# A change to a kernel

A Trainium2 kernel in Tile. Each change is traced through the code before it is run; then its result is given, and at the end why.

## The inputs

From the reference program:

~~~python
D_MODEL = 1024
BATCH = 1
SEQ = 1024
DEPTH = 1
DEC_BATCH = 8
DEC_SEQ = 4
PAST_LEN = 2048
PAGE_SIZE = 128
D_CONV = 512
CONV_WIDTH = 31
HEAD_DIM = 64
HEADS_PER_GROUP = 4
GROUPS = ((128, 1), (512, 4), (2048, 16))
N_ATT_HEADS = HEADS_PER_GROUP * len(GROUPS)
D_ATT = N_ATT_HEADS * HEAD_DIM
D_ATT_OUT = HEADS_PER_GROUP * HEAD_DIM
D_FF = ((8 * D_MODEL + 3 * 256 - 1) // (3 * 256)) * 256
D_PLE = 256
BLK = 128
N_IN = 2 * D_CONV + 3 * D_ATT + 2 * D_MODEL
EPS = 1e-6
NEG_INF = -1e30
kernel_name = "hybrid_conformer_dilated_attn_decode_step"
_first_inputs = setup_inputs
_narrow_inputs = setup_inputs
~~~

The reference program's inputs, by name, type and shape:

~~~text
x_prompt: float32 [1, 1024, 1024]
x_sample: float32 [8, 4, 1024]
state_conv: float32 [1, 8, 30, 512]
cache_kv_g0: float32 [1, 8, 128, 2, 4, 64]
cache_kv_g1: float32 [1, 8, 512, 2, 4, 64]
cache_kv_g2: float32 [1, 8, 2048, 2, 4, 64]
p_prompt: float32 [1, 1, 1024, 256]
p_sample: float32 [1, 8, 4, 256]
g_mix: float32 [1, 1024]
w_in: float32 [1, 1024, 5376]
w_dw: float32 [1, 31, 512]
b_dw: float32 [1, 512]
ln_g: float32 [1, 512]
ln_b: float32 [1, 512]
w_conv_out: float32 [1, 512, 1024]
w_att_out: float32 [1, 256, 1024]
w_out: float32 [1, 1024, 1024]
g_ffn: float32 [1, 1024]
w_ffn_gate: float32 [1, 1024, 2816]
w_ffn_up: float32 [1, 1024, 2816]
w_ffn_down: float32 [1, 2816, 1024]
g_ple: float32 [1, 1024]
w_ple_gate: float32 [1, 1024, 1024]
w_ple: float32 [1, 256, 1024]
g_final: float32 [1024]
~~~

## The kernel

This version passes the check below. Parts that the changes do not touch are left out, as marked.

~~~python
import math
from collections import deque
from contextlib import ExitStack
import concourse.bass as bass
import concourse.tile as tile
from concourse import mybir
from concourse._compat import with_exitstack
F32 = mybir.dt.float32
F32R = mybir.dt.float32r
I32 = mybir.dt.int32
AF = mybir.ActivationFunctionType
OP = mybir.AluOpType
AX = mybir.AxisListType.X
PSUM = bass.MemoryType.PSUM
DRAM = bass.MemoryType.DRAM
D = 1024
DC = 512
TP = 1024
T = 1056
NCH = 3
C = 352
CP = (352, 352, 320)
KD = 8
FT = 22
F_CHUNKS = (6, 6, 5, 5)
EPS = 1e-6
NEG = -1e30
DIL = (1, 4, 16)
NB = (8, 8, 8)
SOFF = (0, 132, 261, 390)
V_MIX, V_FFN, V_PLE, V_FIN, V_BDW, V_LNG, V_LNB, V_WDW = 0, 8, 16, 24, 32, 36, 40, 44
V_N = V_WDW + 4 * 31
PRIO = 300
Q = 264
NS = 2
KEPT = (2, 3, 4, 5, 6)
@with_exitstack
def hybrid_layer(ctx: ExitStack, tc: tile.TileContext, I, O):
    nc = tc.nc
    te, ve, ac, gp, sy = nc.tensor, nc.vector, nc.scalar, nc.gpsimd, nc.sync
    def pool(name, **kw):
        return tc.tile_pool(name=name, bufs=1, reuse_waits="tile", **kw)
    consts = ctx.enter_context(pool("consts"))
    dram = ctx.enter_context(tc.tile_pool(name="dram", bufs=1, space=DRAM))
    wp = ctx.enter_context(pool("w"))
    hs_ = ExitStack()
    hp = hs_.enter_context(pool("h"))
    psx = ctx.enter_context(tc.tile_pool(name="psx", bufs=2, space=PSUM, reuse_waits="tile"))
    ident = consts.tile([128, 128], F32, name="ident")
    ones = consts.tile([128, 128], F32, name="ones")
    vec = consts.tile([128, V_N], F32, name="vec")
    ve.memset(ones, 1.0)
    def vcol(i):
        return vec[:, i:i + 1]
# ... lines 55 to 59 left out
    for i in range(FT):
        order += [(I["w_fg"][i], 8, "pair"), (I["w_fu"][i], 8, "pair")]
    for fc, nf in enumerate(F_CHUNKS):
        order += [(I["w_fd"][fc, i, :, :nf], nf) for i in range(8)]
    order += [(I["w_pg"][i], 8) + ("kept",) * (i in KEPT) for i in range(8)]
    order += [(I["w_pg"][i], 8) for i in range(7) if i not in KEPT]
    order = deque(order)
    staged, ready = deque(), deque()
    keep = [None]
    last_act = [None]
    def stage():
        if order:
            src, n, *kind = order.popleft()
            st = wp.tile([128, 8, 128], F32, name="wst", tag="wst", bufs=2)
            sy.dma_start(st[:, :n, :], src)
            staged.append((st, n, *kind))
    def prepare():
        if staged and "pair" not in staged[0]:
            st, n, *kind = staged.popleft()
            p, b = (keep[0], len(KEPT)) if kind else (wp, 2)
            hi = p.tile([128, 8, 128], F32R, name="whi", tag="whi", bufs=b)
            lo = p.tile([128, 8, 128], F32R, name="wlo", tag="wlo", bufs=b)
            with tc.high_priority(offset=PRIO):
                last_act[0] = ac.activation(hi[:, :n, :], st[:, :n, :], AF.Copy)
                ve.tensor_tensor(lo[:, :n, :], st[:, :n, :], hi[:, :n, :].bitcast(F32), op=OP.subtract)
            ready.append((hi, lo))
            stage()
    def slab():
        if not ready:
            prepare()
        w = ready.popleft()
        prepare()
        return w
    def mm3(ps, w, ks, rhs):
        hi, lo = w
        n = len(ks)
        for i, (k, (rh, rl)) in enumerate(zip(ks, rhs)):
            te.matmul(ps, hi[:, k, :], rh, start=(i == 0), stop=False)
            te.matmul(ps, hi[:, k, :], rl, start=False, stop=False)
            te.matmul(ps, lo[:, k, :], rh, start=False, stop=(i == n - 1))
    STEPS = ("M1", "M5", "M6", "M3", "M7", "M2", "M4")
    def pair_parts(px, n_pairs):
        tags = ((wp, "whi"), (wp, "wlo"), (px, "wx"))
        count = [0]
        def part(x, k):
            p, tag = tags[count[0] % 3]
            count[0] += 1
            t = p.tile([128, 2, k, 128], F32R, name="wq", tag=tag, bufs=2)
            last_act[0] = ac.activation(t[:, 0], x, AF.Copy)
            ve.tensor_tensor(t[:, 1], x, t[:, 0].bitcast(F32), op=OP.subtract)
            return t
        def total(a, b, op, k):
            t = px.tile([128, k, 128], F32, name="ws", tag="ws", bufs=3)
            ve.tensor_tensor(t, a, b, op=op)
            return t
# ... lines 115 to 120 left out
            def s1_():
                sums[1] = total(a21, a22, OP.add, k)
                return part(sums[1], k)
            yield s1_
            def s2_():
                sums[2] = total(sums[1], a11, OP.subtract, k)
                return part(sums[2], k)
# ... lines 128 to 131 left out
            def last():
                t = part(a22, k)
                stage()
                stage()
                return t
            yield last
    class Parts:
        def __init__(self, px, n_pairs, ahead=5):
            self.it, self.ahead, self.made = pair_parts(px, n_pairs), ahead, deque()
        def make(self):
            with tc.high_priority(offset=PRIO):
                f = next(self.it, None)
                if f:
                    self.made.append(f())
        def next(self):
            while len(self.made) <= self.ahead:
                n = len(self.made)
                self.make()
                if len(self.made) == n:
                    break
            return self.made.popleft()
    def mm_part(ps, w, h, start, k):
        for i in range(k):
            te.matmul(ps, w[:, 0, i], h[:, 0, i], start=start and i == 0, stop=False, skip_group_check=True)
            te.matmul(ps, w[:, 0, i], h[:, 1, i], start=False, stop=False, skip_group_check=True)
            te.matmul(ps, w[:, 1, i], h[:, 0, i], start=False, stop=i == k - 1, skip_group_check=True)
    def split(hi, lo, x):
        ac.activation(hi, x, AF.Copy)
        ve.tensor_tensor(lo, x, hi.bitcast(F32), op=OP.subtract)
    def split_gain(hi, lo, x, g):
        ac.activation(hi, x, AF.Copy, scale=g)
        ve.scalar_tensor_tensor(lo, x, g, hi.bitcast(F32), op0=OP.mult, op1=OP.subtract)
    copies = deque()
    def pace(n=1):
        for _ in range(n):
            if copies and last_act[0] is not None:
                dst, src = copies.popleft()
                with tc.issue_after(last_act[0].ins):
                    ac.dma_start(dst, src)
    for nm, rows in (("kg1", 128), ("vg1", 128), ("kg2", 128), ("vg2", 128)):
        for q in range(4):
            copies.append((O["o_" + nm][32 * q:32 * q + 32], I[nm][32 * q:32 * q + 32, 1:, :]))
    for nm in ("kg0", "vg0"):
        copies.append((O["o_" + nm], I[nm][0:32, 4:, :]))
    for b in range(8):
        for q in range(4):
            copies.append((O["o_rest2"][b, 32 * q:32 * q + 32], I["rest2"][b, 32 * q:32 * q + 32]))
    bg, bga = deque(), deque()
    def pump(n, q=None):
        q = bg if q is None else q
        for _ in range(n):
            if q:
                q.popleft()()
    def misc():
        return psx.tile([128, 512], F32, name="misc", tag="misc")
    J3 = (0, 128, 224)
    def rstd_cols(p, sqs, n=float(D)):
        w = 3 * len(sqs)
        ps = misc()
        for i, sq in enumerate(sqs):
            sq = sq if isinstance(sq, list) else [sq]
            for j, o in enumerate(J3):
                for n_, s_ in enumerate(sq):
                    te.matmul(ps[:, 3 * i + j:3 * i + j + 1], s_[:, o:o + 128], ones[:, 0:1],
                              start=n_ == 0, stop=n_ == len(sq) - 1)
        t = p.tile([128, 3, 9], F32, name="nv", tag="nv", bufs=2)
# ... lines 198 to 200 left out
        ve.tensor_scalar(yi, v.bitcast(I32), 1, None, op0=OP.logical_shift_right)
# ... lines 202 to 207 left out
    def rstd_rows(cols, i=0):
        ps = misc()
        for j, o in enumerate(J3):
            te.transpose(ps[:, o:o + 128], cols[:, 3 * i + j:3 * i + j + 1].to_broadcast([128, 128]), ident)
        return ps[:, :C]
    def rstd(p, sq):
        return rstd_rows(rstd_cols(p, [sq]))
    def new_h():
        hi = hp.tile([128, KD, C], F32R, name="hhi", tag="hhi", bufs=3)
        lo = hp.tile([128, KD, C], F32R, name="hlo", tag="hlo", bufs=3)
        return hi, lo
    hT = [None] * NCH
    def pairs(t, n=KD):
        hi, lo = t
        return [(hi[:, k, :], lo[:, k, :]) for k in range(n)]
    ple_d = dram.tile([128, KD, T], F32, name="pled")
    gc_d = [dram.tile([128, T], F32, name=f"gcd{m}") for m in range(KD)]
    ga_d = [dram.tile([128, 2, T], F32, name=f"gad{m}") for m in range(KD)]
    x_d = [dram.tile([128, T], F32, name=f"xd{m}") for m in range(KD)]
    mid_d = [dram.tile([128, T], F32, name=f"midd{f}") for f in range(FT)]
    c_d = [dram.tile([128, 4, C], F32, name=f"cd{c}") for c in range(NCH)]
    scr = [dram.tile([3, 32, 256], F32, name=f"scr{g}") for g in range(3)]
    evs = ExitStack()
    ev = evs.enter_context(pool("ev"))
    def et_tile():
        return ev.tile([128, T], F32, name="et", tag="et", bufs=2)
    p1 = ExitStack()
    mm1 = p1.enter_context(tc.tile_pool(name="mm1", bufs=6, space=PSUM, reuse_waits="tile"))
    def mmtile(p):
        return p.tile([128, 512], F32, name="mm", tag="mm")
    p0 = ExitStack()
    xp = p0.enter_context(pool("x"))
    pin = xp.tile([128, NCH, 2, C], F32, name="pin")
    phl = xp.tile([128, 2, NCH, 2, C], F32R, name="phl")
# ... lines 242 to 244 left out
    for c in range(NCH):
        x = xp.tile([128, KD, C], F32, name="x", tag="x", bufs=3)
        xt.append(x)
    def load_x(c):
        for q in range(4):
            sy.dma_start(xt[c][:, 2 * q:2 * q + 2], I["x"][c, :, 2 * q:2 * q + 2])
    load_x(0)
    sy.dma_start(vec, I["vec"])
    sy.dma_start(ident, I["ident"])
    for c in range(1, NCH):
        sy.dma_start(pin[:, c], I["p"][c])
    stage()
    load_x(1)
    load_x(2)
    split(phl[:, 0, 0], phl[:, 1, 0], pin[:, 0])
    wple = slab()
    def squares(c):
        x = xt[c]
        sqs = []
        for q in range(4):
            sq = xp.tile([128, 2, C], F32, name="sq", tag="sq", bufs=8)
            ac.activation(sq, x[:, 2 * q:2 * q + 2], AF.Square)
            sqs.append(sq)
        if c == 0:
            for q in range(1, 4):
                ve.tensor_tensor(sqs[0], sqs[0], sqs[q], op=OP.add)
        else:
            gp.tensor_tensor(sqs[0], sqs[0], sqs[1], op=OP.add)
            ve.tensor_tensor(sqs[2], sqs[2], sqs[3], op=OP.add)
            ve.tensor_tensor(sqs[0], sqs[0], sqs[2], op=OP.add)
# ... lines 275 to 277 left out
    def scale(c, r):
        x = xt[c]
        hT[c] = hi, lo = new_h()
        for k in range(KD):
            ve.scalar_tensor_tensor(x[:, k], x[:, k], vcol(V_MIX + k), r, op0=OP.mult, op1=OP.mult)
            ac.activation(hi[:, k], x[:, k], AF.Copy)
            (gp if k % 2 else ve).tensor_tensor(lo[:, k], x[:, k], hi[:, k].bitcast(F32), op=OP.subtract)
    def ple_tiles(m0, w):
        ets = [xp.tile([128, T], F32, name="pe", tag="pe", bufs=5) for _ in range(4)]
        for c in range(NCH):
            for m in range(4):
                ps = mmtile(mm1)
                mm3(ps[:, :C], w, [2 * m, 2 * m + 1],
                    [(phl[:, 0, c, k], phl[:, 1, c, k]) for k in range(2)])
                ac.activation(ets[m][:, c * C:(c + 1) * C], ps[:, :C], AF.Copy)
        for m in range(4):
            sy.dma_start(ple_d[:, m0 + m], ets[m])
    with tc.high_priority(offset=PRIO):
        cols = [rstd_cols(xp, [squares(0)]), rstd_cols(xp, [squares(c) for c in (1, 2)])]
        scale(0, rstd_rows(cols[0]))
# ... lines 298 to 301 left out
    with tc.high_priority(offset=PRIO):
# ... lines 303 to 306 left out
    def proj(evac, psp):
        w = slab()
        for c in range(NCH):
            ps = mmtile(psp)
            mm3(ps[:, :C], w, range(KD), pairs(hT[c]))
            with tc.high_priority(offset=PRIO):
                evac(c, ps)
        if psp is mm1:
            pace(1)
    cv = ExitStack()
    up = cv.enter_context(pool("u"))
    acc = up.tile([128, 4, T], F32, name="acc")
    U = up.tile([128, 4, 30 + TP], F32, name="U")
    Us = up.tile([128, 4, 8, 34], F32, name="Us")
    win = up.tile([128, 32, 31], F32, name="win")
    ve.memset(U[:, :, 0:30], 0.0)
    sy.dma_start(Us, I["state"])
    def conv_ops(ct):
        w0 = V_WDW + 31 * ct
        def first():
            ve.tensor_scalar(acc[:, ct, :TP], U[:, ct, :TP], vcol(w0), vcol(V_BDW + ct),
                             op0=OP.mult, op1=OP.add)
        bg.append(first)
        def tap(j):
            def f():
                ve.scalar_tensor_tensor(acc[:, ct, :TP], U[:, ct, j:j + TP], vcol(w0 + j),
                                        acc[:, ct, :TP], op0=OP.mult, op1=OP.add)
            return f
        for j in range(1, 31):
            bg.append(tap(j))
        def samp():
            u = Us[:, ct]
            src = bass.AP(tensor=u.tensor, offset=u.offset, ap=[u.ap[0], [34, 8], [1, 4], [1, 31]])
            wv = vec[:, w0:w0 + 31]
            wb = wv[:, None, :].to_broadcast([128, 32, 31]).rearrange("p (b n) j -> p b n j", n=4)
            w4 = win.rearrange("p (b n) j -> p b n j", n=4)
            ve.tensor_tensor(w4, src, wb, op=OP.mult)
        def samp2():
            so = acc[:, ct, TP:].rearrange("p (n b) -> p b n", b=8)
            w4 = win.rearrange("p (b n) j -> p b n j", n=4)
            ve.tensor_reduce(so, w4, axis=AX, op=OP.add)
            ve.tensor_scalar(acc[:, ct, TP:], acc[:, ct, TP:], vcol(V_BDW + ct), None, op0=OP.add)
        bg.append(samp)
        bg.append(samp2)
    def layer_norm():
        s2s = []
        for c in range(NCH):
            a = acc[:, :, c * C:(c + 1) * C]
            t = up.tile([128, 2, C], F32, name="lt", tag="lt", bufs=2)
            ve.tensor_tensor(t, a[:, :2], a[:, 2:], op=OP.add)
            ve.tensor_tensor(t[:, 0], t[:, 0], t[:, 1], op=OP.add)
            ps = misc()
            te.matmul(ps[:, :C], ones, t[:, 0], start=True, stop=True)
            s2 = up.tile([128, C], F32, name="ls", tag="ls", bufs=3)
            for k in range(4):
# ... lines 362 to 364 left out
                else:
                    q = up.tile([128, C], F32, name="lq", tag="lq", bufs=2)
                    ac.activation(q, a[:, k], AF.Square)
                    ve.tensor_tensor(s2, s2, q, op=OP.add)
            s2s.append(s2)
        cols = rstd_cols(up, s2s, float(DC))
        for c in range(NCH):
# ... lines 372 to 377 left out
    for ct in range(4):
        sig = et_tile()
        proj(lambda c, ps: ac.activation(sig[:, c * C:(c + 1) * C], ps[:, :C], AF.Sigmoid), mm1)
        def glu(c, ps):
            n = CP[c]
            ve.tensor_tensor(U[:, ct, 30 + c * C:30 + c * C + n], ps[:, :n], sig[:, c * C:c * C + n],
                             op=OP.mult)
            if n < C:
                ve.tensor_tensor(Us[:, ct, :, 30:34].rearrange("p b n -> p n b"),
                                 ps[:, n:C].rearrange("p (n b) -> p n b", b=8),
                                 sig[:, TP:].rearrange("p (n b) -> p n b", b=8), op=OP.mult)
        proj(glu, mm1)
        conv_ops(ct)
    sy.dma_start(O["o_convp"], U[:, :, TP:TP + 30])
    sy.dma_start(O["o_convs"], Us)
    for dst in gc_d + [d[:, 0] for d in ga_d]:
        et = et_tile()
        proj(lambda c, ps: ac.activation(et[:, c * C:(c + 1) * C], ps[:, :C], AF.Sigmoid), mm1)
        sy.dma_start(dst, et)
    pump(1000)
    with tc.high_priority():
        layer_norm()
# ... lines 400 to 403 left out
    ohi = op_.tile([128, 2, T], F32R, name="ohi")
    olo = op_.tile([128, 2, T], F32R, name="olo")
    sp = os_.enter_context(pool("samp", side="right"))
    p2 = ExitStack()
    ap_ = p2.enter_context(pool("att"))
    psm = p2.enter_context(tc.tile_pool(name="mm2", bufs=2, space=PSUM, reuse_waits="tile"))
    pss = p2.enter_context(tc.tile_pool(name="ps_s", bufs=2, space=PSUM, reuse_waits="tile"))
    psn = p2.enter_context(tc.tile_pool(name="ps_n", bufs=1, space=PSUM, reuse_waits="tile"))
    ap_.tile([128, 3, 8, 2], F32, name="mcol", tag="mcol", bufs=2)
    for nm, sh, b in ([(f"vt{g}", [128, 8, 2, 65], 1) for g in range(3)] +
                      [("pt", [128, 512], 2), ("bcot", [128, 2, 512], 2), ("negm", [128, 3, 8, 2], 1),
                       ("rl", [128, 8], 2), ("S2", [128, 2, 1024], 1), ("S1", [128, 2, 1536], 1),
                       ("mrow", [2, TP], 1), ("bias", [128, 2, 256], 1)] +
                      [(nm, [128, T], 1) for nm in "qkv"] + [("S0", [128, 2, 1920], 1)]):
        ap_.tile(sh, F32, name=nm, tag=nm, bufs=b)
    CK = 8
    oacc = sp.tile([128, 3, 64], F32, name="oacc")
    sv = sp.tile([128, 8, 3], F32, name="sv")
    def sample_ops(g):
        n_new = 4 if g == 0 else 1
        nk = 128 + n_new
        st = {}
        def load():
            st["s"] = sp.tile([128, 132], F32, name="sc", tag="sc", bufs=1)
            st["b"] = sp.tile([128, 132], F32, name="sbias", tag="sbias", bufs=1)
            sy.dma_start(st["b"][:, :nk], I["sbias"][:, SOFF[g]:SOFF[g + 1]])
            st["q"] = a = sp.tile([128, 64], F32, name="sq", tag="sq", bufs=2)
            sy.dma_start(a, scr[g][0].rearrange("t (h d) -> (t h) d", d=64))
            for i, nm in ((1, "k"), (2, "v")):
                st[nm] = b = sp.tile([128, 4, 64], F32, name="sn" + nm, tag="sn" + nm, bufs=1)
                if g == 0:
                    for j in range(4):
                        sy.dma_start(b[32 * j:32 * j + 32],
                                     scr[g][i].rearrange("(n b) (h d) -> (b h) n d", n=4, d=64))
                else:
                    sy.dma_start(b[:, 0], scr[g][i].rearrange("t (h d) -> (t h) d", d=64))
        def k_part(kt, off, n):
            gp.tensor_tensor(kt, kt, st["q"][:, None, :].to_broadcast([128, n, 64]), op=OP.mult)
            ve.tensor_reduce(st["s"][:, off:off + n], kt, axis=AX, op=OP.add)
        def smax():
            s = st["s"][:, :nk]
            ve.tensor_tensor(s, s, st["b"][:, :nk], op=OP.add)
            ve.tensor_reduce(sv[:, 0, g:g + 1], s, axis=AX, op=OP.max)
            ve.tensor_scalar(sv[:, 1, g:g + 1], sv[:, 0, g:g + 1], -1.0, None, op0=OP.mult)
            ac.activation(s, s, AF.Exp, bias=sv[:, 1, g:g + 1], accum_out=sv[:, 2, g:g + 1])
        def v_part(vt, off, n):
            gp.tensor_tensor(vt, vt, st["s"][:, off:off + n, None].to_broadcast([128, n, 64]), op=OP.mult)
            if not st.get("o"):
                ve.tensor_reduce(oacc[:, g], vt.rearrange("p n d -> p d n"), axis=AX, op=OP.add)
                st["o"] = True
                return
            if n > 1:
                pr = sp.tile([128, 64], F32, name="pr", tag="pr", bufs=2)
                ve.tensor_reduce(pr, vt.rearrange("p n d -> p d n"), axis=AX, op=OP.add)
            else:
                pr = vt[:, 0]
            ve.tensor_tensor(oacc[:, g], oacc[:, g], pr, op=OP.add)
        def steps(nm, part):
            for i in range(0, 128, CK):
                def f(i=i):
                    kt = sp.tile([128, CK, 64], F32, name="kt", tag="kt", bufs=4)
                    sy.dma_start(kt, I[f"{nm}g{g}"][:, i:i + CK, :])
                    part(kt, i, CK)
                bg.append(f)
            bg.append(lambda: part(st[nm][:, :n_new], 128, n_new))
        bg.append(load)
        steps("k", k_part)
        bg.append(smax)
        steps("v", v_part)
    def sample_out():
        ve.tensor_reduce(sv[:, 3, 0:1], sv[:, 0], axis=AX, op=OP.max)
        ve.tensor_scalar(sv[:, 3, 1:2], sv[:, 3, 0:1], -1.0, None, op0=OP.mult)
        ac.activation(sv[:, 4], sv[:, 0], AF.Exp, bias=sv[:, 3, 1:2])
        ve.tensor_tensor(sv[:, 5], sv[:, 4], sv[:, 2], op=OP.mult)
        ve.tensor_reduce(sv[:, 6, 0:1], sv[:, 5], axis=AX, op=OP.add)
        ve.reciprocal(sv[:, 6, 1:2], sv[:, 6, 0:1])
        ve.tensor_scalar(sv[:, 7], sv[:, 4], sv[:, 6, 1:2], None, op0=OP.mult)
        ve.tensor_scalar(oacc[:, 0], oacc[:, 0], sv[:, 7, 0:1], None, op0=OP.mult)
        for g in (1, 2):
            ve.scalar_tensor_tensor(oacc[:, 0], oacc[:, g], sv[:, 7, g:g + 1], oacc[:, 0],
                                    op0=OP.mult, op1=OP.add)
        ps = misc()
        te.transpose(ps[:64, :128], oacc[:, 0], ident)
        so = sp.tile([128, 2, 32], F32, name="so")
        src = ps[:64, :128].rearrange("d (t h) -> d h t", h=4)
        for e in range(2):
            ve.tensor_copy(so[64 * e:64 * e + 64], src[:, e::2, :])
        split(ohi[:, :, TP:], olo[:, :, TP:], so)
    def group_view(t, g):
        return t[:, :TP].rearrange("p (r u) -> p u r", r=DIL[g])
    def evac_group(t, g, c, ps, i):
        d, n = DIL[g], CP[c]
        def cp(out, src):
            if i == 3:
                ve.tensor_copy(out, src)
            else:
                ac.activation(out, src, AF.Copy, scale=0.125 if i == 0 else 1.0)
        if d == 1:
            cp(t[:, c * C:(c + 1) * C], ps[:, :C])
            return
        u0, un = c * C // d, n // d
        cp(group_view(t, g)[:, u0:u0 + un, :], ps[:, :n].rearrange("p (u r) -> p u r", r=d))
        if n < C:
            cp(t[:, TP:], ps[:, n:C])
    def blocks(g):
        if g == 0:
            return [(128 * b, 128 * max(b - 1, 0), 256 if b else 128, 0 if b else 128) for b in range(8)]
        if g == 1:
            return [(256 * r + 128 * ub, 256 * r, 128 + 128 * ub, 128 - 128 * ub)
                    for r in range(4) for ub in range(2)]
        return [(128 * j, 128 * j, 128, 0) for j in range(8)]
    BL = [blocks(g) for g in range(3)]
    SW = [sum(b[2] for b in BL[g]) for g in range(3)]
    def softmax_ops(pair, S, VT, mcol):
        st = {}
        def rows(g, hf):
            def f():
                if "row" not in st:
                    st["row"] = ap_.tile([2, TP], F32, name="mrow", tag="mrow", bufs=1)
                mrow = st["row"]
                ps = misc()
                for b in range(4):
                    te.transpose(ps[0:2, 128 * b:128 * b + 128], mcol[:, g, 4 * hf + b, :], ident)
                if g == 0:
                    ve.tensor_copy(mrow[:, 512 * hf:512 * hf + 512], ps[0:2, :])
                    return
                d = DIL[g]
                nat = mrow.rearrange("e (u r) -> e u r", r=d)[:, :, d // 2 * hf:d // 2 * (hf + 1)]
                ve.tensor_tensor(nat, nat, ps[0:2, :].rearrange("e (r u) -> e u r", r=d // 2), op=OP.max)
            return f
        def back():
            mrow = st["row"]
            mrow2 = ap_.tile([128, 2, 512], F32, name="mrow2", tag="bcot", bufs=2)[0:2].rearrange(
                "e a b -> e (a b)")
            ve.tensor_copy(mrow2.rearrange("e (r u) -> e r u", r=16),
                           mrow.rearrange("e (u r) -> e r u", r=16))
            ps = misc()
            for g in range(3):
                for b in range(8):
                    if g == 0:
                        src = mrow[:, 128 * b:128 * b + 128]
                    elif g == 1:
                        r, ub = b // 2, b % 2
                        src = mrow.rearrange("e (u r) -> e r u", r=4)[:, r, 128 * ub:128 * ub + 128]
                    else:
                        src = mrow2[:, 128 * b:128 * b + 128]
                    i = 2 * (8 * g + b)
                    te.transpose(ps[:, i:i + 2], src, ident[0:2, 0:2])
            st["neg"] = ap_.tile([128, 3, 8, 2], F32, name="negm", tag="negm", bufs=1)
            ve.tensor_scalar(st["neg"].rearrange("p g b e -> p (g b e)"), ps[:, :48], -1.0, None,
                             op0=OP.mult)
        ops = [rows(g, hf) for g in range(3) for hf in range(2)] + [back]
        for e in range(2):
            hd = {}
            def begin(hd=hd):
                hd["N"] = [psn.tile([128, 512], F32, name=f"N{i}", tag=f"N{i}") for i in range(2)]
                hd["started"] = [False, False]
            def pv(hd, bank, out, vk, p):
                te.matmul(out, vk, p, start=not hd["started"][bank], stop=False, skip_group_check=True)
                hd["started"][bank] = True
# ... lines 564 to 570 left out
            def part_op(i0, e=e, hd=hd, todo=todo):
                def f():
                    if i0 == 0:
                        begin(hd)
                    part = todo[i0:i0 + 4]
                    Nb = hd["N"]
                    ps = pss.tile([128, 512], F32, name="ps_s", tag="ps_s")
                    for i, (g, b, kb, so, head, off, nk) in enumerate(part):
                        if head:
                            sb = S[g][:, e, off:off + nk]
                            ac.activation(sb, sb, AF.Exp, bias=st["neg"][:, g, b, e:e + 1])
                    for i, (g, b, kb, so, head, off, nk) in enumerate(part):
                        te.transpose(ps[:, 128 * i:128 * i + 128], S[g][:, e, so:so + 128], ident)
                    pt = ap_.tile([128, 512], F32, name="pt", tag="pt", bufs=2)
                    n = 128 * len(part)
                    if pair or (i0 // 4) % 2:
                        ac.activation(pt[:, :n], ps[:, :n], AF.Copy)
                    else:
                        ve.tensor_copy(pt[:, :n], ps[:, :n])
                    for i, (g, b, kb, so, head, off, nk) in enumerate(part):
                        p = pt[:, 128 * i:128 * i + 128]
                        vk = VT[g][:, kb, e, :]
                        if g == 0:
                            pv(hd, b // 4, Nb[b // 4][:65, 128 * (b % 4):128 * (b % 4) + 128], vk, p)
                        elif g == 1:
                            r, ub = b // 2, b % 2
                            pv(hd, ub, Nb[ub][:65].rearrange("p (u r) -> p r u", r=4)[:, r, :], vk, p)
                        else:
                            for hf in range(2):
                                pv(hd, hf,
                                   Nb[hf][:65].rearrange("p (u r) -> p r u", r=16)[:, 2 * b:2 * b + 2, :],
                                   vk, p.rearrange("k (r u) -> k r u", r=2)[:, :, 32 * hf:32 * hf + 32])
                return f
            ops += [part_op(i0) for i0 in range(0, len(todo), 4)]
            def recip(e=e, hd=hd):
                t = ap_.tile([128, 2, 512], F32, name="lrow", tag="bcot", bufs=2)
                ps = misc()
                for hf in range(2):
                    ac.activation(t[64:65, hf], hd["N"][hf][64:65, :], AF.Copy)
                for b in range(8):
                    te.transpose(ps[:, b:b + 1], t[64:65, b // 4, 128 * (b % 4):128 * (b % 4) + 128],
                                 ident[64:65, 64:65])
                hd["rl"] = ap_.tile([128, 8], F32, name="rl", tag="rl", bufs=2)
                ve.reciprocal(hd["rl"], ps[:, :8])
            def fin(hf, e=e, hd=hd):
                def f():
                    t = ap_.tile([128, 2, 512], F32, name="bcot", tag="bcot", bufs=2)
                    ps = misc()
                    for b in range(4):
                        te.transpose(ps[:64, 128 * b:128 * b + 128],
                                     hd["rl"][:, 4 * hf + b:4 * hf + b + 1].to_broadcast([128, 64]), ident)
                    ac.activation(t[:64, 0], ps[:64, :], AF.Copy)
                    h = slice(64 * e, 64 * e + 64)
                    ve.tensor_tensor(t[h, 1], hd["N"][hf][:64, :], t[:64, 0], op=OP.mult)
                    s = slice(512 * hf, 512 * hf + 512)
                    split(ohi[h, pair, s], olo[h, pair, s], t[h, 1])
                return f
            ops += [recip, fin(0), fin(1)]
        bga.extend(ops)
    for pair in range(2):
        S, VT = [], []
        mcol = ap_.tile([128, 3, 8, 2], F32, name="mcol", tag="mcol", bufs=2)
        for g in range(3):
            bt = ap_.tile([128, 2, 256 if g < 2 else 128], F32, name="bias", tag="bias", bufs=1)
            sy.dma_start(bt, I[f"bias{g}"][pair])
            qkv = []
            for i, nm in enumerate("qkv"):
                t = ap_.tile([128, T], F32, name=nm, tag=nm, bufs=1)
                qkv.append(t)
                proj(lambda c, ps: evac_group(t, g, c, ps, i), psm)
                if i == 1:
                    q, k = qkv
                    s = ap_.tile([128, 2, SW[g]], F32, name=f"S{g}", tag=f"S{g}", bufs=1)
                    S.append(s)
                    off = 0
                    for b0 in range(0, 8, 2):
                        pss2 = [pss.tile([128, 2, 256], F32, name="ps_s", tag="ps_s") for e in range(2)]
                        for b in (b0, b0 + 1):
                            q0, k0, nk, _ = BL[g][b]
                            for e in range(2):
                                h = slice(64 * e, 64 * e + 64)
                                te.matmul(pss2[e][:, b - b0, :nk], q[h, q0:q0 + 128], k[h, k0:k0 + nk],
                                          start=True, stop=True)
                        for b in (b0, b0 + 1):
                            q0, k0, nk, o = BL[g][b]
                            for e in range(2):
                                ve.tensor_tensor_reduce(out=s[:, e, off:off + nk], in0=pss2[e][:, b - b0, :nk],
                                                        in1=bt[:, e, o:o + nk], scale=1.0, scalar=-3e38,
                                                        op0=OP.add, op1=OP.max,
                                                        accum_out=mcol[:, g, b, e:e + 1])
                            off += nk
            v = qkv[2]
            for i, t in ((0, k), (1, v)):
                if g == 0:
                    sy.dma_start(O["o_p0"][i, pair], t[:, 896:1024])
                elif g == 1:
                    sy.dma_start(O["o_p1"][i, pair],
                                 t[:, :TP].rearrange("p (r u) -> p r u", r=4)[:, :, 128:])
                else:
                    sy.dma_start(O["o_p2"][i, pair], t[:, :TP])
            vt = ap_.tile([128, 8, 2, 65], F32, name=f"vt{g}", tag=f"vt{g}", bufs=1)
            VT.append(vt)
            ve.memset(vt[:, :, :, 64:65], 1.0)
            for b0 in range(0, 8, 4):
                ps = misc()
                for b in range(4):
                    te.transpose(ps[:, 128 * b:128 * b + 128],
                                 v[:, 128 * (b0 + b):128 * (b0 + b) + 128], ident)
                for e in range(2):
                    ac.activation(vt[:, b0:b0 + 4, e, :64],
                                  ps.rearrange("p (b e d) -> p b e d", b=4, e=2)[:, :, e, :], AF.Copy)
            ps = misc()
            for i in range(3):
                te.transpose(ps[0:32, 128 * i:128 * i + 128], qkv[i][:, TP:], ident)
            st = ap_.tile([32, 3, 128], F32, name="stok", tag="bcot", bufs=2)
            ac.activation(st, ps[0:32, :384].rearrange("p (i f) -> p i f", i=3), AF.Copy)
            sy.dma_start(scr[g][:, :, 128 * pair:128 * pair + 128].rearrange("i t f -> t i f"), st)
            sy.dma_start(O["o_new"][g, :, :, 128 * pair:128 * pair + 128].rearrange("i t f -> t i f"),
                         st[:, 1:, :])
        softmax_ops(pair, S, VT, mcol)
        pump(1000, bga)
    cT = []
    for c in range(NCH):
        hi, lo = new_h()
        for q in range(2):
            et = et_tile()
            e2 = et[:, :2 * C].rearrange("p (k t) -> p k t", k=2)
            sy.dma_start(e2, c_d[c][:, 2 * q:2 * q + 2])
            split(hi[:, 2 * q:2 * q + 2], lo[:, 2 * q:2 * q + 2], e2)
        cT.append((hi, lo))
    for m in range(KD):
        if m % 2 == 0:
            w = slab()
        et = et_tile()
        sy.dma_start(et, gc_d[m])
        for c in range(NCH):
            s = slice(c * C, (c + 1) * C)
            ps = mmtile(psm)
            mm3(ps[:, :C], w, range(4 * (m % 2), 4 * (m % 2) + 4), pairs(cT[c], 4))
            ve.tensor_tensor(et[:, s], ps[:, :C], et[:, s], op=OP.mult)
        sy.dma_start(ga_d[m][:, 1], et)
    for g in range(3):
        sample_ops(g)
    bg.append(sample_out)
    pump(len(bg))
    p2.close()
    evs.close()
    mm = ctx.enter_context(tc.tile_pool(name="mm3", bufs=6, space=PSUM, reuse_waits="tile"))
    ga_dma = [None]
    def ga_load(c, m):
        s = slice(c * C, (c + 1) * C)
        t = lp.tile([128, 2, C], F32, name="ga", tag="ga", bufs=6)
        ga_dma[0] = sy.dma_start(t, ga_d[m][:, :, s])
        return t
    sqa = [None] * NCH
    def cs_(c):
        return slice(c * C, (c + 1) * C)
    def accum_sq(p, c, m, end=False, at=None, into=None):
        x = x1[:, m if at is None else at, cs_(c)]
        if m == 0:
            sqa[c] = p.tile([128, C], F32, name="sqa", tag="sqa", bufs=3) if into is None else into
            ac.activation(sqa[c], x, AF.Square)
        else:
            t = p.tile([128, C], F32, name="sqt", tag="sqt", bufs=2)
            ac.activation(t, x, AF.Square)
            if end:
                sqa[c] = [sqa[c], t]
            else:
                ve.tensor_tensor(sqa[c], sqa[c], t, op=OP.add)
    def to_input(p, c, m, gain, into):
        accum_sq(p, c, m, into=into)
        hi, lo = hT[c]
        split_gain(hi[:, m], lo[:, m], x1[:, m, cs_(c)], vcol(gain + m))
    def norm_done(p, cs):
        cols = rstd_cols(p, [sqa[c] for c in cs])
        for i, c in enumerate(cs):
            ac.activation(rT[:, cs_(c)], rstd_rows(cols, i), AF.Copy)
    mix0 = ExitStack()
    lm = mix0.enter_context(pool("mix0"))
    mixes = [(lm.tile([128, KD, C], F32R, name="mh"), lm.tile([128, KD, C], F32R, name="ml")),
             new_h(), new_h()]
    late = ExitStack()
    lp = late.enter_context(pool("late"))
    ga_next = ga_load(0, 0)
    for m in range(KD):
        if m % 4 == 0:
            w = slab()
        for c in range(NCH):
            s = slice(c * C, (c + 1) * C)
            ga = ga_next if c + m == 0 else ga_load(c, m)
            ps = mmtile(mm)
            mm3(ps[:, :C], w, [2 * (m % 4), 2 * (m % 4) + 1],
                [(ohi[:, k, s], olo[:, k, s]) for k in range(2)])
            ve.tensor_tensor(ga[:, 0], ps[:, :C], ga[:, 0], op=OP.mult)
            gp.tensor_tensor(ga[:, 0], ga[:, 0], ga[:, 1], op=OP.add)
            split(mixes[c][0][:, m], mixes[c][1][:, m], ga[:, 0])
    os_.close()
    late.close()
    xp1 = ctx.enter_context(pool("x1", side="right"))
    x1 = xp1.tile([128, KD, T], F32, name="x1")
    rT = xp1.tile([128, T], F32, name="r")
# ... lines 772 to 774 left out
    KH = KD // 2
    B = {}
    def blk(s, k, t):
        o = (2 * s + t) * Q
        return x1[:, KH * k:KH * k + KH, o:o + Q]
    def put(j, s, x):
        split(B[j, s][:, 0], B[j, s][:, 1], x)
    def room(steps):
        for j in steps:
            for s in range(NS):
                B[j, s] = fh.tile([128, 2, KH, Q], F32R, name="hq", tag="hq", bufs=NS * len(steps))
    room(("M1", "M5"))
    def sets(m, t):
        return x1[:, m].rearrange("p (s t q) -> p s t q", s=NS, t=2)[:, :, t]
    lq = ExitStack()
    lp = lq.enter_context(pool("lateq"))
    def x_load(m):
        for c in (1, 2, 0):
            with tc.issue_after(ga_dma[0].ins):
                sy.dma_start(x1[:, m:m + 2, cs_(c)], I["x"][c, :, m:m + 2])
# ... lines 795 to 832 left out
        ve.tensor_tensor(blk(s, 1, 0), blk(s, 1, 0), blk(s, 0, 0), op=OP.subtract)
        put("M4", s, blk(s, 1, 0))
    for f in range(FT):
        X, V, Z, G, U = ({} for _ in range(5))
        for j in STEPS:
            w = parts.next()
            for s in range(NS):
# ... lines 840 to 848 left out
                if j == "M1":
                    G[s] = fe.tile([128, 2, Q], F32, name="fg", tag="fg", bufs=3)
                    ac.activation(G[s][:, 0], bank, AF.Copy)
                elif j == "M5":
                    U[s] = fe.tile([128, Q], F32, name="fu", tag="fu", bufs=3)
# ... lines 854 to 883 left out
    msts = [msp.tile([128, T], F32, name=f"mst{i}") for i in range(3)]
    fp = fs.enter_context(pool("ffn", side="right"))
    rooms = [fp.tile([128, 2, T], F32R, name=f"mid{i}") for i in range(max(F_CHUNKS) + 1)]
    nfc = len(F_CHUNKS)
    mids = deque()
    def mid_load(f):
        st, mid = msts[f % len(msts)], rooms[-1 - f % len(rooms)]
        sy.dma_start(st, mid_d[f])
        with tc.high_priority(offset=2 * PRIO):
            split(mid[:, 0], mid[:, 1], st)
        mids.append((mid[:, 0], mid[:, 1]))
# ... lines 895 to 915 left out
    def y_out(c, r):
        for k in range(0, KD, 2):
            y = lp2.tile([128, 2, C], F32, name="y", tag="y", bufs=4)
            (ve if c == 2 else gp).tensor_tensor(y, x1[:, k:k + 2, cs_(c)], r[:, None, :].to_broadcast([128, 2, C]),
                                                 op=OP.mult)
            (sy if k % 4 else ac).dma_start(O["o_y"][c, :, k:k + 2], y)
    pls = [None] * NCH
    wpg = [None] * KD
    for cs, ms in (((0, 1), range(KD)), ((2,), (7, 2, 3, 4, 5, 6, 0, 1))):
        for i, m in enumerate(ms):
# ... lines 926 to 928 left out
            for c in cs:
                s = slice(c * C, (c + 1) * C)
                pl = lp2.tile([128, C], F32, name="pl", tag="pl", bufs=6)
# ... lines 932 to 934 left out
                sg = lp2.tile([128, C], F32, name="sg", tag="sg", bufs=3)
# ... lines 936 to 948 left out
def _layout(inp):
# ... lines 950 to 952 left out
    out = {}
    def tok(xp, xs, kt):
        x = np.concatenate([xp[0], xs.transpose(1, 0, 2).reshape(32, -1)], axis=0)
        return np.ascontiguousarray(x.T.reshape(kt, 128, NCH, C).transpose(2, 1, 0, 3))
    out["x"] = tok(a["x_prompt"], a["x_sample"], 8)
    out["p"] = tok(a["p_prompt"][0], a["p_sample"][0], 2)
    def tiles(w):
        K, M = w.shape
        return np.ascontiguousarray(w.reshape(K // 128, 128, M // 128, 128).transpose(2, 1, 0, 3))
    def slabs(w):
        t = tiles(w)
        n = 8 // t.shape[2]
        return np.ascontiguousarray(
            t.reshape(t.shape[0] // n, n, 128, t.shape[2], 128).transpose(0, 2, 1, 3, 4)
            .reshape(t.shape[0] // n, 128, 8, 128))
# ... lines 968 to 972 left out
    for pair in range(2):
# ... lines 974 to 990 left out
    def cols(v):
        return v.reshape(-1, 128).T
# ... lines 993 to 996 left out
    st = np.zeros((128, 4, 8, 34), f)
# ... lines 998 to 1000 left out
    for i, nm in enumerate("kv"):
# ... lines 1002 to 1033 left out
_OUTS = {
# ... lines 1035 to 1053 left out
    def prompt(a, n):
        return a.reshape(2, 2, 2, 64, n).transpose(4, 0, 1, 2, 3).reshape(1, 1, n, 2, 4, 64)
# ... lines 1056 to 1058 left out
    new = r["o_new"].reshape(3, 2, 4, 8, 4, 64).transpose(0, 1, 3, 2, 4, 5)
# ... lines 1060 to 1063 left out
        both = []
# ... lines 1065 to 1067 left out
        res.append(np.stack(both, axis=3))
# ... lines 1069 to 1072 left out
def _program(shapes):
    import concourse.bacc as bacc
    nc = bacc.Bacc("TRN2", target_bir_lowering=False, num_devices=1)
    I = {k: nc.dram_tensor("in_" + k, s, F32, kind="ExternalInput").ap() for k, s in shapes.items()}
    O = {k: nc.dram_tensor(k, s, F32, kind="ExternalOutput").ap() for k, s in _OUTS.items()}
    with tile.TileContext(nc, schedule_with_timeline_sim=True) as tc:
        hybrid_layer(tc, I, O)
    return nc
def kernel(**inputs):
    from concourse.bass_utils import run_bass_kernel_spmd as _run
    arrays = _layout(inputs)
    nc = _program({k: v.shape for k, v in arrays.items()})
    r = _run(nc, [{"in_" + k: v for k, v in arrays.items()}], core_ids=[0])
    return _collect(r.results[0])
~~~

## The check

Each version is built for the chip and then run in the instruction-level simulator with its race detector on. The run must end, and the outputs must be finite and agree with the reference within bounds. A version can fail by a data race, a semaphore race, a deadlock, NaN or inf, wrong values, a read of memory that it has not written, or a refusal by the build. The simulator fills memory that was never written with NaN and refuses most reads of bytes that still belong to an earlier tile. Tile gives a tile its slot at its first write; tiles of one tag take their slots in the order in which the code first writes them, while other ready work may be reordered; a deadlock over slots is found when the kernel is built.

## Change 1, to the kernel above

~~~diff
--- before.py
+++ after.py
@@ -31,6 +31,7 @@
 V_MIX, V_FFN, V_PLE, V_FIN, V_BDW, V_LNG, V_LNB, V_WDW = 0, 8, 16, 24, 32, 36, 40, 44
 V_N = V_WDW + 4 * 31
 PRIO = 300
+PACE = 5
 Q = 264
 NS = 2
 KEPT = (2, 3, 4, 5, 6)
@@ -226,7 +227,7 @@
     x_d = [dram.tile([128, T], F32, name=f"xd{m}") for m in range(KD)]
     mid_d = [dram.tile([128, T], F32, name=f"midd{f}") for f in range(FT)]
     c_d = [dram.tile([128, 4, C], F32, name=f"cd{c}") for c in range(NCH)]
-    scr = [dram.tile([3, 32, 256], F32, name=f"scr{g}") for g in range(3)]
+    scr = [[dram.tile([3, 32, 128], F32, name=f"scr{i}{g}") for g in range(3)] for i in range(2)]
     evs = ExitStack()
     ev = evs.enter_context(pool("ev"))
     def et_tile():
@@ -416,27 +417,29 @@
                        ("mrow", [2, TP], 1), ("bias", [128, 2, 256], 1)] +
                       [(nm, [128, T], 1) for nm in "qkv"] + [("S0", [128, 2, 1920], 1)]):
         ap_.tile(sh, F32, name=nm, tag=nm, bufs=b)
-    CK = 8
+    CK, HK = 8, 64
     oacc = sp.tile([128, 3, 64], F32, name="oacc")
     sv = sp.tile([128, 8, 3], F32, name="sv")
-    def sample_ops(g):
+    vacc = sp.tile([128, CK, 64], F32, name="vacc")
+    both = sp.tile([128, 64], F32, name="both")
+    ve.tensor_tensor(both, ident[:, :64], ident[:, 64:], op=OP.add)
+    def rows(t, width, first, pair, n):
+        return bass.AP(tensor=t.tensor, offset=t.offset + 2 * pair * width + first,
+                       ap=[[4 * width, 32], [width, 2], [1, n]])
+    def sample_ops(pair, g):
         n_new = 4 if g == 0 else 1
-        nk = 128 + n_new
+        nk = HK + n_new
         st = {}
         def load():
-            st["s"] = sp.tile([128, 132], F32, name="sc", tag="sc", bufs=1)
-            st["b"] = sp.tile([128, 132], F32, name="sbias", tag="sbias", bufs=1)
-            sy.dma_start(st["b"][:, :nk], I["sbias"][:, SOFF[g]:SOFF[g + 1]])
+            st["s"] = sp.tile([128, HK + 4], F32, name="sc", tag="sc", bufs=2)
+            st["b"] = b = sp.tile([128, HK + 4], F32, name="sbias", tag="sbias", bufs=2)
+            gp.memset(b[0:64, HK:], NEG)
+            for hf in range(2):
+                n = nk if hf else HK
+                sy.dma_start(b[64 * hf:64 * hf + 64, :n], rows(I["sbias"], SOFF[3], SOFF[g] + HK * hf, pair, n))
             st["q"] = a = sp.tile([128, 64], F32, name="sq", tag="sq", bufs=2)
-            sy.dma_start(a, scr[g][0].rearrange("t (h d) -> (t h) d", d=64))
-            for i, nm in ((1, "k"), (2, "v")):
-                st[nm] = b = sp.tile([128, 4, 64], F32, name="sn" + nm, tag="sn" + nm, bufs=1)
-                if g == 0:
-                    for j in range(4):
-                        sy.dma_start(b[32 * j:32 * j + 32],
-                                     scr[g][i].rearrange("(n b) (h d) -> (b h) n d", n=4, d=64))
-                else:
-                    sy.dma_start(b[:, 0], scr[g][i].rearrange("t (h d) -> (t h) d", d=64))
+            for hf in range(2):
+                sy.dma_start(a[64 * hf:64 * hf + 64], scr[pair][g][0].rearrange("t (e d) -> (t e) d", d=64))
         def k_part(kt, off, n):
             gp.tensor_tensor(kt, kt, st["q"][:, None, :].to_broadcast([128, n, 64]), op=OP.mult)
             ve.tensor_reduce(st["s"][:, off:off + n], kt, axis=AX, op=OP.add)
@@ -447,48 +450,68 @@
             ve.tensor_scalar(sv[:, 1, g:g + 1], sv[:, 0, g:g + 1], -1.0, None, op0=OP.mult)
             ac.activation(s, s, AF.Exp, bias=sv[:, 1, g:g + 1], accum_out=sv[:, 2, g:g + 1])
         def v_part(vt, off, n):
-            gp.tensor_tensor(vt, vt, st["s"][:, off:off + n, None].to_broadcast([128, n, 64]), op=OP.mult)
-            if not st.get("o"):
-                ve.tensor_reduce(oacc[:, g], vt.rearrange("p n d -> p d n"), axis=AX, op=OP.add)
-                st["o"] = True
-                return
-            if n > 1:
-                pr = sp.tile([128, 64], F32, name="pr", tag="pr", bufs=2)
-                ve.tensor_reduce(pr, vt.rearrange("p n d -> p d n"), axis=AX, op=OP.add)
+            p = st["s"][:, off:off + n, None].to_broadcast([128, n, 64])
+            if off == 0:
+                gp.tensor_tensor(vacc, vt, p, op=OP.mult)
             else:
-                pr = vt[:, 0]
-            ve.tensor_tensor(oacc[:, g], oacc[:, g], pr, op=OP.add)
+                gp.tensor_tensor(vt, vt, p, op=OP.mult)
+                ve.tensor_tensor(vacc[:, :n], vacc[:, :n], vt, op=OP.add)
+        def kt_tile():
+            return sp.tile([128, CK, 64], F32, name="kt", tag="kt", bufs=4)
         def steps(nm, part):
-            for i in range(0, 128, CK):
+            for i in range(0, HK, CK):
                 def f(i=i):
-                    kt = sp.tile([128, CK, 64], F32, name="kt", tag="kt", bufs=4)
-                    sy.dma_start(kt, I[f"{nm}g{g}"][:, i:i + CK, :])
+                    kt = kt_tile()
+                    for hf in range(2):
+                        sy.dma_start(kt[64 * hf:64 * hf + 64].rearrange("p n d -> p (n d)"),
+                                     rows(I[f"{nm}g{g}"], 128 * 64, (HK * hf + i) * 64, pair, CK * 64))
                     part(kt, i, CK)
                 bg.append(f)
-            bg.append(lambda: part(st[nm][:, :n_new], 128, n_new))
+            def new():
+                kt = kt_tile()
+                src = scr[pair][g]["qkv".index(nm)]
+                gp.memset(kt[0:64, :n_new], 0.0)
+                if g == 0:
+                    for j in range(4):
+                        sy.dma_start(kt[64 + 16 * j:80 + 16 * j, :4],
+                                     src.rearrange("(n b) (e d) -> (b e) n d", n=4, d=64))
+                else:
+                    sy.dma_start(kt[64:, 0], src.rearrange("t (e d) -> (t e) d", d=64))
+                part(kt[:, :n_new], HK, n_new)
+            bg.append(new)
         bg.append(load)
         steps("k", k_part)
         bg.append(smax)
         steps("v", v_part)
-    def sample_out():
+        bg.append(lambda: ve.tensor_reduce(oacc[:, g], vacc.rearrange("p n d -> p d n"), axis=AX, op=OP.add))
+    def sample_out(pair):
         ve.tensor_reduce(sv[:, 3, 0:1], sv[:, 0], axis=AX, op=OP.max)
-        ve.tensor_scalar(sv[:, 3, 1:2], sv[:, 3, 0:1], -1.0, None, op0=OP.mult)
+        ps = misc()
+        te.transpose(ps[0:1, :128], sv[:, 3, 0:1], ident)
+        room = sp.tile([128, CK, 64], F32, name="kt", tag="kt", bufs=4)
+        row, ow = room[0:1, 0:2], room[:, 2:4].rearrange("p a b -> p (a b)")[:, :65]
+        o, so = room[0:64, 4], room[:, 5, :32]
+        ve.tensor_copy(row.rearrange("o h t -> o (h t)"), ps[0:1, :128])
+        ve.tensor_tensor(row[:, 0], row[:, 0], row[:, 1], op=OP.max)
+        ve.tensor_copy(row[:, 1], row[:, 0])
+        te.transpose(ps[:, 128:129], row.rearrange("o h t -> o (h t)"), ident[0:1, 0:1])
+        ve.tensor_scalar(sv[:, 3, 1:2], ps[:, 128:129], -1.0, None, op0=OP.mult)
         ac.activation(sv[:, 4], sv[:, 0], AF.Exp, bias=sv[:, 3, 1:2])
         ve.tensor_tensor(sv[:, 5], sv[:, 4], sv[:, 2], op=OP.mult)
-        ve.tensor_reduce(sv[:, 6, 0:1], sv[:, 5], axis=AX, op=OP.add)
-        ve.reciprocal(sv[:, 6, 1:2], sv[:, 6, 0:1])
-        ve.tensor_scalar(sv[:, 7], sv[:, 4], sv[:, 6, 1:2], None, op0=OP.mult)
-        ve.tensor_scalar(oacc[:, 0], oacc[:, 0], sv[:, 7, 0:1], None, op0=OP.mult)
+        ve.tensor_reduce(ow[:, 64:65], sv[:, 5], axis=AX, op=OP.add)
+        ve.tensor_scalar(ow[:, :64], oacc[:, 0], sv[:, 4, 0:1], None, op0=OP.mult)
         for g in (1, 2):
-            ve.scalar_tensor_tensor(oacc[:, 0], oacc[:, g], sv[:, 7, g:g + 1], oacc[:, 0],
+            ve.scalar_tensor_tensor(ow[:, :64], oacc[:, g], sv[:, 4, g:g + 1], ow[:, :64],
                                     op0=OP.mult, op1=OP.add)
         ps = misc()
-        te.transpose(ps[:64, :128], oacc[:, 0], ident)
-        so = sp.tile([128, 2, 32], F32, name="so")
-        src = ps[:64, :128].rearrange("d (t h) -> d h t", h=4)
+        te.matmul(ps[:64, :65], both, ow, start=True, stop=True)
+        ve.reciprocal(sv[:64, 6, 0:1], ps[:64, 64:65])
+        ve.tensor_scalar(o, ps[:64, :64], sv[:64, 6, 0:1], None, op0=OP.mult)
+        ps = misc()
+        te.transpose(ps[:64, :64], o, ident[:64, :64])
         for e in range(2):
-            ve.tensor_copy(so[64 * e:64 * e + 64], src[:, e::2, :])
-        split(ohi[:, :, TP:], olo[:, :, TP:], so)
+            ve.tensor_copy(so[64 * e:64 * e + 64], ps[:64, :64].rearrange("d (t e) -> d e t", e=2)[:, e])
+        split(ohi[:, pair, TP:], olo[:, pair, TP:], so)
     def group_view(t, g):
         return t[:, :TP].rearrange("p (r u) -> p u r", r=DIL[g])
     def evac_group(t, g, c, ps, i):
@@ -638,6 +661,7 @@
                 t = ap_.tile([128, T], F32, name=nm, tag=nm, bufs=1)
                 qkv.append(t)
                 proj(lambda c, ps: evac_group(t, g, c, ps, i), psm)
+                pump(PACE)
                 if i == 1:
                     q, k = qkv
                     s = ap_.tile([128, 2, SW[g]], F32, name=f"S{g}", tag=f"S{g}", bufs=1)
@@ -684,11 +708,15 @@
                 te.transpose(ps[0:32, 128 * i:128 * i + 128], qkv[i][:, TP:], ident)
             st = ap_.tile([32, 3, 128], F32, name="stok", tag="bcot", bufs=2)
             ac.activation(st, ps[0:32, :384].rearrange("p (i f) -> p i f", i=3), AF.Copy)
-            sy.dma_start(scr[g][:, :, 128 * pair:128 * pair + 128].rearrange("i t f -> t i f"), st)
+            sy.dma_start(scr[pair][g].rearrange("i t f -> t i f"), st)
             sy.dma_start(O["o_new"][g, :, :, 128 * pair:128 * pair + 128].rearrange("i t f -> t i f"),
                          st[:, 1:, :])
+            sample_ops(pair, g)
+        bg.append(lambda: sample_out(pair))
         softmax_ops(pair, S, VT, mcol)
-        pump(1000, bga)
+        while bga:
+            pump(4, bga)
+            pump(2)
     cT = []
     for c in range(NCH):
         hi, lo = new_h()
@@ -709,9 +737,7 @@
             mm3(ps[:, :C], w, range(4 * (m % 2), 4 * (m % 2) + 4), pairs(cT[c], 4))
             ve.tensor_tensor(et[:, s], ps[:, :C], et[:, s], op=OP.mult)
         sy.dma_start(ga_d[m][:, 1], et)
-    for g in range(3):
-        sample_ops(g)
-    bg.append(sample_out)
+        pump(PACE)
     pump(len(bg))
     p2.close()
     evs.close()
~~~

### Trace

1. The hunks, in order.
   - `PACE = 5` is new.
   - `scr` becomes two lists of three DRAM tiles `[3, 32, 128]`, indexed by pair.
   - The sample block: `HK = 64`; new `vacc`, `both` and `rows`; `sample_ops(pair, g)` splits keys over partition halves; `sc` and `sbias` get 2 bufs; the `sn*` and `pr` tags go; `kt` (4 bufs) also carries the new keys and values.
   - `sample_out(pair)` combines halves through two transposes and a matmul in `misc` banks, and writes `ohi[:, pair, TP:]` and `olo[:, pair, TP:]`.
   - `pump(PACE)` after each attention `proj`.
   - The `stok` store goes to `scr[pair][g]`; `sample_ops(pair, g)` is queued there, and `bg.append(lambda: sample_out(pair))` after the groups.
   - `pump(1000, bga)` becomes a loop of `pump(4, bga)` and `pump(2)`.
   - The gate loop gains `pump(PACE)`; the old queueing at the end goes.

2. `scr`: is every byte written before `load` reads it? The store `sy.dma_start(scr[pair][g].rearrange("i t f -> t i f"), st)` covers 32 x 3 x 128, the whole tile. `sample_ops(pair, g)` is called two statements later, so all its closures run after that store is traced, and Tile orders the DRAM read behind the write. Closed.

3. `rows` for `sbias`: the stride per slot is 4 x 390, the second dim steps 390 over two heads, and the offset is `2 * pair * 390 + first`. For slot t and head e this gives row 4t + 2·pair + e. The last row is 4·31 + 2 + 1 = 127, inside 128. For `kg`, width is 128 x 64 = 8192, and the last start is (64 + 56)·64 = 7680, plus 512 gives 8192, exactly the row end. The source has dims [32, 2, n] against a destination [64, n]: the counts agree, and the stepping dims are on the DRAM side. Whether the builder balances these dims is not shown; no fault is claimed there.

4. First halves: partitions 0 to 63 hold keys 0 to 63, and 64 to 127 hold keys 64 to 127 plus the new ones. Are columns 64 up in the lower half written? `gp.memset(b[0:64, HK:], NEG)` fills the bias, and `gp.memset(kt[0:64, :n_new], 0.0)` fills the products' input. For g = 0 four DMAs write partitions 64 + 16j to 80 + 16j, j = 0..3, reaching 128, with columns 0..3. For g > 0 one DMA writes column 0 on 64 partitions, and `part` gets `kt[:, :1]`. All the bytes read are written. The masked score is about -1e30, whose exponential after subtracting the max is 0.

5. `vacc`: at off 0 `gp.tensor_tensor(vacc, vt, p, op=OP.mult)` rewrites all 8 slots. The later parts add, and the new part touches `:n`. The reduce runs before the next group's off 0, in queue order, so the write after read is tracked by Tile.

6. `sample_out` arithmetic: `sv[:, 3, 0:1]` transposes to `ps[0:1, :128]`, `row` is [1, 2, 64], and the max over halves is copied to both and transposed back with `ident[0:1, 0:1]`. `both` is 1 where p mod 64 equals the column, so the matmul sums the halves of `ow`. No GpSimd operation takes PSUM; VectorE reads one PSUM input per instruction. The Trainium skill's PSUM page allows these reads and requires TensorE output there. These operands are legal.

7. Which value does `pair` have inside `lambda: sample_out(pair)`? The lambda has no default argument, so it reads the loop variable of `for pair in range(2)` at call time. `sample_ops` takes its pair as a parameter and is safe, and its inner `g` is also a parameter. The lambda is safe only if it is popped while the loop is still at pair 0, so the queue length must be counted.

8. Items per `sample_ops`: `load` 1, k steps 64/8 = 8 plus `new` 1, `smax` 1, v steps 8 plus 1, final reduce 1. That is 21. `bg` is empty at the start, because `pump(1000)` drained the convolution: four channels of 1 + 30 + 2 = 33 make 132.

9. Pair 0 by hand. Group 0: three `pump(5)` find nothing, then 21 queued. Group 1: 15 popped, 6 left, 21 more makes 27. Group 2: 15 popped, 12 left, 21 more makes 33. The lambda makes 34.

10. Drain loop: `ops` starts with 6 `rows` and `back`, 7. Each e adds the `part_op`s and 3 more. The lines that form `todo` are left out, but its entries are 128-wide pieces of `S`. The widths 1920, 1536 and 1024 give 15 + 12 + 8 = 35 pieces, so 9 part operations if each piece appears once. Total 7 + 2·(9 + 3) = 31. The loop runs 8 times and pops 16 from `bg`: 18 remain, the lambda last. To reach the lambda the loop would need 17 trips, more than 64 `bga` operations, about twice what the widths allow.

11. Pair 1, group 0: three `pump(5)` pop 15, leaving `new` for v, the reduce and the lambda. Then `sample_ops(1, 0)` adds 21. The first `pump(5)` of group 1 pops the lambda third. `pair` is 1 then, so `split(ohi[:, pair, TP:], olo[:, pair, TP:], so)` writes slot 1 with pair 0's heads. Pair 1's own lambda, run later, overwrites slot 1, with `pair` still 1.

12. Who else writes `ohi[:, 0, TP:]`? `fin` writes `ohi[h, pair, s]` with s ending at 1024 = TP, so columns 1024 to 1055 of slot 0 in both `ohi` and `olo` have no writer. The old `split(ohi[:, :, TP:], ...)` covered both slots; it is gone. The reader is `[(ohi[:, k, s], olo[:, k, s]) for k in range(2)]` with c = 2, s = 704..1055, k = 0. It takes 32 columns never written under this tile: NaN filling, or bytes of an earlier tile, in the mixing matmul.

13. Remaining places. `kt` rotates over 4 slots with each use ended before the next needs it; `room` is used only within `sample_out`. The three `misc` tiles there are taken in turn with 2 bufs, the first finished with `ps[:, 128:129]` before the second is written. The last `pump(len(bg))` drains everything before `p2.close()`. No earlier stop appears.

14. Weighing: the late-bound `pair` is independent of scheduling, as it is decided while tracing Python. It leaves 32 sample columns of pair 0's attention output unwritten, and the mix matmul reads them. The read itself is met before any wrong or non-finite output. The forecast is a read of unwritten memory, with NaN as its consequence if the simulator lets the read through.

Verdict before the run: it reads memory that it has not written, or goes out of bounds (chance of passing: 4 in 100).

### Result

The version read memory that it had not written, or went out of bounds.

~~~text
RuntimeError: Attempt to read data for sbuf tensor ohi_2914 (id: 165) accessed memory that's potentially conflicting with
  - pe_458 (line 287, id: 52)
~~~

## Trying a fix

Steps 7, 11 and 12 found this: the late-bound `pair` leaves columns 1024 to 1055 of slot 0 unwritten, so reading `ohi_2914` meets `pe_458`, an earlier tile made at line 287. A default argument fixes the pair at queueing; the other queued closures take parameters.

~~~diff
--- before.py
+++ after.py
@@ -713,5 +713,5 @@
                          st[:, 1:, :])
             sample_ops(pair, g)
-        bg.append(lambda: sample_out(pair))
+        bg.append(lambda pair=pair: sample_out(pair))
         softmax_ops(pair, S, VT, mcol)
         while bga:
~~~

Pair 0's queued call now writes slot 0 and pair 1's writes slot 1, in both `ohi` and `olo`, so the mixing matmul finds its 32 sample columns written. No tile, slot or queue item is added. `sv` and `oacc` are reused by pair 1 only after pair 0's output is queued ahead. The remaining risk is a hidden numerical fault in the new half-combining arithmetic, which the recount of rows and masks does not show. Chance of passing: 90 in 100.

The patched version passed the check.

The pass confirms the late-bound `pair` as the fault, and the default argument cures it: each call writes its own slot. Nothing of the change is given up and no wait is added. The arithmetic over key halves, named as the remaining risk, met the bounds on the check's inputs; the patched version was not run on a chip. The printed lines show no other place to mend.

## Why change 1 failed

The rule that decides is Python's: a lambda without a default argument looks its free variable up when it is called, not when it is queued. The refusal of the read is the check's own rule. Before the change one `sample_out` took no pair and its `split` filled both slots, so the time of the call did not matter. A chip would be harmed too (not run): by the code, pair 0's sample heads are lost and whatever bytes lie there enter the matmul.

The trace in hindsight. The forecast was right. Steps 7 to 12 decide the case and hold, and the run of the patched version bears them out. Step 10 rests on the left-out lines that form `todo`, as it says, though its margin is about a factor of two.

Step 12 left open NaN filling or an earlier tile's bytes; the message settles it as an earlier tile. The doubt of step 3, whether the builder takes the dims of `rows`, is settled for the build by the patched version, which keeps those lines.

To carry over. When work is moved into a queue that is drained across loop trips, check which loop variables its closures read when popped, and count the queue to see in which trip they run; then check that every slice the removed write covered still has a writer.
